# A change to a kernel

A Trainium2 kernel in Tile for eight cores. Each change is traced through the code before it is run; then its result is given, and at the end why.

## The inputs

From the reference program:

~~~python
D_MODEL = 1024
BATCH = 1
SEQ = 1024
DEPTH = 1
PLE_DIM = 256
NORM_EPS = 1e-6
S5_WIDTH = 512
S5_GROUP = 16
S5_GROUPS = S5_WIDTH // S5_GROUP
S5_STATE = 64
S5_DT_MIN = 1e-3
S5_DT_MAX = 1e-1
LRU_WIDTH = 1280
LRU_HEADS = 10
LRU_HEAD_DIM = LRU_WIDTH // LRU_HEADS
LRU_C = 8.0
CONV_WIDTH = 4
IN_SPLITS = (
    S5_WIDTH,
    2 * S5_WIDTH,
    2 * S5_WIDTH + LRU_WIDTH,
    2 * S5_WIDTH + 2 * LRU_WIDTH,
    2 * S5_WIDTH + 2 * LRU_WIDTH + D_MODEL,
)
IN_COLS = 2 * S5_WIDTH + 2 * LRU_WIDTH + 2 * D_MODEL
kernel_name = 'hybrid_s5_rglru_gated_parallel'
~~~

The reference program's inputs, by name, type and shape, before any split over the cores:

~~~text
x: bfloat16 [1, 1024, 1024]
p: bfloat16 [1, 1, 1024, 256]
g_pre: bfloat16 [1, 1024]
w_in: bfloat16 [1, 1024, 5632]
s5_a_re: bfloat16 [1, 32, 64]
s5_a_im: bfloat16 [1, 32, 64]
s5_log_dt: bfloat16 [1, 32]
s5_b_re: bfloat16 [1, 32, 64, 16]
s5_b_im: bfloat16 [1, 32, 64, 16]
s5_c_re: bfloat16 [1, 32, 16, 64]
s5_c_im: bfloat16 [1, 32, 16, 64]
s5_d: bfloat16 [1, 512]
w_glu: bfloat16 [1, 512, 1024]
w_bs: bfloat16 [1, 512, 1024]
conv_w: bfloat16 [1, 4, 1280]
conv_b: bfloat16 [1, 1280]
lru_w_a: bfloat16 [1, 10, 128, 128]
lru_b_a: bfloat16 [1, 1280]
lru_w_x: bfloat16 [1, 10, 128, 128]
lru_b_x: bfloat16 [1, 1280]
lru_lambda: bfloat16 [1, 1280]
w_bl: bfloat16 [1, 1280, 1024]
w_out: bfloat16 [1, 1024, 1024]
g_post: bfloat16 [1, 1024]
w_ple: bfloat16 [1, 256, 1024]
w_ple_gate: bfloat16 [1, 1024, 1024]
~~~

## The kernel

This version passes the check below.

~~~python
import math
from concourse import bass, mybir
from concourse.libnrt import PhysicalAddress, get_dma_mask_from_physical, logical_to_physical_core_id
from concourse.masks import make_identity
AF = mybir.ActivationFunctionType
OP = mybir.AluOpType
BF = mybir.dt.bfloat16
F32 = mybir.dt.float32
I32 = mybir.dt.int32
EPS = 1e-6
ALL = [list(range(8))]
def input_shard_spec():
    A = ("core_a", "core_b", "hbm")
    return {
        "x": (None, A, None),
        "p": (None, None, A, None),
        "s5_a_re": (None, A, None),
        "s5_a_im": (None, A, None),
        "s5_log_dt": (None, A),
        "s5_b_re": (None, A, None, None),
        "s5_b_im": (None, A, None, None),
        "s5_c_re": (None, A, None, None),
        "s5_c_im": (None, A, None, None),
        "s5_d": (None, A),
    }
def kernel(tc, ins, outs):
    nc = tc.nc
    V, S, G, PE, SP = nc.vector, nc.scalar, nc.gpsimd, nc.tensor, nc.sync
    with (
        tc.sbuf_pool(name="sb", bufs=1) as sb,
        tc.psum_pool(name="ps", bufs=1) as pp,
        tc.manual_schedule(),
    ):
        def T(shape, dt, name, **kw):
            return sb.tile(shape, dt, name=name, **kw)
        def mm(name):
            return pp.tile([128, 512], F32, name=name, tag="mm", bufs=4)
        def tp(shape, dt, name):
            return pp.tile(shape, dt, name=name, tag="tp", bufs=1)
        def TS(o, i, s1, s2, o0, o1=None, eng=None):
            if o1 is None:
                (eng or V).tensor_scalar(out=o, in0=i, scalar1=s1, scalar2=None, op0=o0)
            else:
                (eng or V).tensor_scalar(out=o, in0=i, scalar1=s1, scalar2=s2, op0=o0, op1=o1)
        def TT(o, a, b, op, eng=None):
            (eng or V).tensor_tensor(out=o, in0=a, in1=b, op=op)
        def STT(o, a, s, b, o0, o1, **kw):
            V.scalar_tensor_tensor(out=o, in0=a, scalar=s, in1=b, op0=o0, op1=o1, **kw)
        def t4(name, shape=(128, 4), dt=F32):
            return T(list(shape), dt, name)
        def bcast_last(ap, n):
            return ap.unsqueeze(len(ap.shape)).broadcast_to([*ap.shape, n])
        xo = T([128, 1024], BF, "xo")
        SP.dma_start(out=xo[:], in_=ins["x"][0])
        rows = T([32, 128], BF, "rows")
        S.dma_start(out=rows[0:8, :], in_=ins["g_pre"][0].rearrange("(k p) -> k p", p=128))
        one1 = T([128, 1], F32, "one1")
        V.memset(one1[:], 1.0)
        hT = [T([128, 9, 256], BF, f"hT{j}", tag=f"big{j}") for j in range(4)]
        for j in range(4):
            V.memset(hT[j][:, 0, :].rearrange("p (k i) -> p k i", k=2)[:, :, 125:128], 0.0)
        pv = V.partition_id()
        qv = nc.s_assert_within(V.snap(pv & 3), 0, 3)
        gv4 = nc.s_assert_within(V.snap((pv >> 2) * 4), 0, 4)
        pv8 = nc.s_assert_within(pv, 0, 7)
        vheads = (
            nc.s_assert_within(V.snap(pv + (pv >> 2)), 0, 8),
            nc.s_assert_within(V.snap((pv >> 2) * 5 + 4), 0, 9),
        )
        dmy = T([128, 1], F32, "dmy", bufs=2)
        S.activation(dmy[:], one1[:], AF.Sqrt)
        idb = T([128, 128], BF, "idb")
        make_identity(nc, idb[:])
        ioi = T([128, 137], I32, "ioi", tag="ioi")
        G.iota(ioi[:, 0:9], pattern=[[1, 9]], base=0, channel_multiplier=0)
        G.iota(ioi[:, 9:137], pattern=[[8, 128]], base=0, channel_multiplier=0)
        iof = T([128, 137], F32, "iof", tag="iof")
        G.tensor_copy(iof[:], ioi[:])
        pid = SP.partition_id()
        h0 = nc.s_assert_within(SP.snap(pid + (pid >> 2)), 0, 8)
        he_ = nc.s_assert_within(SP.snap((pid >> 2) * 5 + 4), 0, 9)
        heads = (h0, he_)
        wsb = T([128, 8, 896], BF, "wsb", tag="wsb")
        def wload(c0, n, start):
            SP.dma_start(
                out=wsb[:, :, c0:c0 + n],
                in_=ins["w_in"][0, :, bass.ds(start, n)].rearrange("(k p) n -> p k n", p=128),
            )
        wload(0, 64, pid * 64)
        wload(64, 64, pid * 64 + 512)
        wload(128, 128, h0 * 128 + 1024)
        lrow = T([80, 128], BF, "lrow")
        SP.dma_start(out=lrow[0:40, :], in_=ins["conv_w"][0].rearrange("t (h d) -> (t h) d", d=128))
        for i, nm in enumerate(("conv_b", "lru_b_a", "lru_b_x", "lru_lambda")):
            SP.dma_start(out=lrow[40 + 10 * i:50 + 10 * i, :], in_=ins[nm][0].rearrange("(h d) -> h d", d=128))
        srow = T([9, 64], BF, "srow")
        cnl = T([64, 2, 64], BF, "cnl")
        bst = T([128, 2, 4, 16], BF, "bst")
        ldt = T([128, 4], BF, "ldt")
        G.dma_start(out=ldt[:], in_=ins["s5_log_dt"][0:1, :].broadcast_to([128, 4]))
        G.dma_start(out=srow[0:4, :], in_=ins["s5_a_re"][0])
        G.dma_start(out=srow[4:8, :], in_=ins["s5_a_im"][0])
        G.dma_start(out=srow[8:9, :], in_=ins["s5_d"][0:1, :])
        hcc = tc.collective(replica_groups=ALL, shared_outs=[t[:] for t in hT], sems=4)
        cc = hcc.__enter__()
        G.dma_start(out=cnl[:, 0, :], in_=ins["s5_c_re"][0].rearrange("g c n -> (g c) n"))
        G.dma_start(out=cnl[:, 1, :], in_=ins["s5_c_im"][0].rearrange("g c n -> (g c) n"))
        sgn = T([128, 1], F32, "sgn")
        V.memset(sgn[0:64], 1.0)
        V.memset(sgn[64:128], -1.0)
        TWO_PI = 6.283185
        hpi = T([128, 1], F32, "hpi")
        V.memset(hpi[:], TWO_PI / 4)
        u2 = T([128, 4, 128], BF, "u2")
        lxp = T([128, 1028], BF, "lxp", tag="lxp")
        V.memset(lxp[:, 0:3], 0.0)
        Sx = T([128, 4, 132], BF, "Sx")
        V.memset(Sx[:, :, 0:1], 0.0)
        AE = T([128, 4, 128], F32, "AE")
        V.memset(AE[:, :, 0:1], 0.0)
        cy = T([128, 4], F32, "cy")
        V.memset(cy[:], 0.0)
        Xp = T([128, 8, 320], BF, "Xp", tag="Xp")
        Xq = T([128, 4, 576], BF, "Xq")
        G.memset(Xq[:], 0.0)
        gpt = tp([128, 8], BF, "gpt")
        PE.transpose(gpt[:], rows[0:8, :], idb[0:8, 0:8])
        gpre = T([128, 8], F32, "gpre")
        junk = T([128, 1024], BF, "junk", tag="mj")
        ss = T([128, 2], F32, "ss")
        S.activation(junk[:, 0:512], xo[:, 0:512], AF.Square, scale=1.0 / 32, accum_out=ss[:, 0:1])
        STT(junk[:, 512:1024], xo[:, 512:1024], 1.0 / 1024, xo[:, 512:1024], OP.mult, OP.mult, accum_out=ss[:, 1:2])
        ve = T([128, 1], F32, "ve")
        STT(ve[:], ss[:, 0:1], EPS, ss[:, 1:2], OP.add, OP.add)
        sq = T([128, 1], F32, "sq")
        S.activation(sq[:], ve[:], AF.Sqrt)
        S.preload_act_table_set("natural_log_exp_and_others")
        rstd = T([128, 1], F32, "rstd")
        V.reciprocal(rstd[:], sq[:])
        V.tensor_copy(gpre[:], gpt[:])
        hn = T([128, 1024], BF, "hn", tag="hn")
        hown = [T([128, 2, 128], BF, f"hown{j}", tag=f"hown{j}") for j in range(4)]
        hpss = []
        for j in range(4):
            if j % 2 == 0:
                cs = slice(j * 256, j * 256 + 512)
                TS(hn[:, cs], xo[:, cs], rstd[:], None, OP.mult)
            hps = pp.tile([128, 2, 128], BF, name="hps", tag="y", bufs=2) if j < 2 else pp.tile([128, 2, 128], BF, name="hps", tag="mm", bufs=4)
            for k in range(2):
                PE.transpose(hps[:, k, :], hn[:, j * 256 + k * 128:j * 256 + k * 128 + 128], idb[:])
            hpss.append(hps)
        for j in range(4):
            TT(hown[j][:], hpss[j][:], bcast_last(gpre[:, 2 * j:2 * j + 2], 128), OP.mult)
        def send(cc, i, dst, src, **pat):
            inc = cc.remote_dma_broadcast_einops(dst, src, remote_sem=cc.sems[i], **pat)
            cc.wait_inc(cc.sems[i], inc, acquire=[dst])
        for j in range(4):
            send(cc, j, hT[j][:, 1:9, :], hown[j][:].rearrange("p k i -> p (k i)"), repeat="R p f -> S p R f")
        hcc.__exit__(None, None, None)
        V.tensor_copy(wsb[0:1, 0, 256:257], hown[3][0:1, 0, 0:1])
        V.tensor_copy(wsb[0:1, 0, 384:640:128], hown[3][0:1, 0, 0:2])
        V.tensor_copy(wsb[0:1, 0, 640:641], hown[3][0:1, 0, 0:1])
        V.tensor_copy(bst[0:128, 0:2, 0, 0], hown[3][:, 0, 0:2])
        for hf in range(2):
            SP.dma_start(out=bst[hf * 64:hf * 64 + 64, 0], in_=ins["s5_b_re"][0].rearrange("g n c -> n g c"))
            SP.dma_start(out=bst[hf * 64:hf * 64 + 64, 1], in_=ins["s5_b_im"][0].rearrange("g n c -> n g c"))
        wload(256, 128, he_ * 128 + 1024)
        wload(640, 256, pid * 256 + 3584)
        wa = T([128, 2, 128], BF, "wa")
        wx = T([128, 2, 128], BF, "wx")
        V.tensor_copy(wa[0:1, :, 0], hown[3][0:1, 0, 0:2])
        V.tensor_copy(wx[0:1, :, 0], hown[3][0:1, 0, 0:2])
        for u in range(2):
            SP.dma_start(out=wa[:, u, :], in_=ins["lru_w_a"][0, bass.ds(heads[u], 1)].rearrange("u i j -> i (u j)"))
            SP.dma_start(out=wx[:, u, :], in_=ins["lru_w_x"][0, bass.ds(heads[u], 1)].rearrange("u i j -> i (u j)"))
        wload(384, 128, h0 * 128 + 2304)
        wload(512, 128, he_ * 128 + 2304)
        Vp = T([128, 2368], BF, "Vp")
        dt_ = t4("dt_")
        S.activation(dt_[:], ldt[:], AF.Exp)
        spp = tp([64, 9], BF, "spp")
        PE.transpose(spp[:], srow[:], idb[0:9, 0:9])
        spar = T([128, 9], F32, "spar")
        V.tensor_copy(spar[0:64], spp[:])
        V.tensor_copy(spar[64:128], spp[:])
        warm = mm("warm")
        for _ in range(4):
            PE.matmul(warm[:], lhsT=hn[:, 896:1024], rhs=hn[:, 0:512], start=True, stop=True)
        are, aim, dsk = spar[:, 0:4], spar[:, 4:8], spar[0:64, 8:9]
        zr, zi = t4("zr"), t4("zi")
        TT(zi[:], aim, dt_[:], OP.mult)
        TT(zr[:], are, dt_[:], OP.mult)
        MAGIC = 12582912.0
        fr, kq = t4("fr"), t4("kq")
        TS(fr[:], zi[:], 1.0 / (2 * math.pi), None, OP.mult)
        TS(kq[:], fr[:], MAGIC, None, OP.add)
        STT(fr[:], kq[:], MAGIC, fr[:], OP.subtract, OP.subtract)
        EE = t4("EE", (128, 9, 4))
        TT(EE[:], bcast_last(iof[:, 0:9], 4), zr[:].unsqueeze(1).broadcast_to([128, 9, 4]), OP.mult)
        frs = t4("frs")
        TS(frs[:], fr[:], sgn[:], None, OP.mult)
        th = t4("th")
        S.activation(EE[:], EE[:], AF.Exp)
        qq = T([128, 548], F32, "qq", tag="z1")
        qp = qq[:, 0:36].rearrange("p (m g) -> p m g", g=4)
        TT(qp, bcast_last(iof[:, 0:9], 4), fr[:].unsqueeze(1).broadcast_to([128, 9, 4]), OP.mult)
        lps = pp.tile([128, 80], BF, name="lps", tag="S", bufs=1)
        PE.transpose(lps[:], lrow[:], idb[0:80, 0:80])
        lpar = T([128, 8, 2], F32, "lpar")
        for u in range(2):
            V.tensor_copy(lpar[:, :, u:u + 1], lps[:].rearrange("p (i h) -> p i h", h=10)[:, :, bass.ds(vheads[u], 1)])
        lam = lpar[:, 7, :]
        nab = T([128, 2], F32, "nab")
        STT(nab[:], lam, -1.0, lam, OP.mult, OP.min)
        ee = T([128, 2], F32, "ee")
        S.activation(ee[:], nab[:], AF.Exp)
        dn, dn2 = t4("dn"), t4("dn2")
        TT(dn[:], are, are, OP.mult)
        TT(dn2[:], aim, aim, OP.mult)
        TT(dn[:], dn[:], dn2[:], OP.add)
        V.reciprocal(dn[:], dn[:])
        uu = T([128, 2], F32, "uu")
        TS(uu[:], ee[:], 1.0, None, OP.add)
        TT(
            qq[:, 36:548].rearrange("p (g b) -> p g b", g=4),
            iof[:, 9:137].unsqueeze(1).broadcast_to([128, 4, 128]), bcast_last(frs[:], 128), OP.mult,
        )
        lu = T([128, 2], F32, "lu")
        S.activation(lu[:], uu[:], AF.Ln)
        S.preload_act_table_set("silu_and_others")
        S.activation(th[:], zr[:], AF.Tanh, scale=0.5)
        cps = tp([64, 2, 64], BF, "cps")
        for j in range(2):
            PE.transpose(cps[:, j, :], cnl[:, j, :], idb[0:64, 0:64])
        for _ in range(2):
            PE.matmul(warm[:], lhsT=hn[:, 896:1024], rhs=hn[:, 0:512], start=True, stop=True)
        pq = PE.partition_id()
        q2 = nc.s_assert_within(PE.snap((pq & 3) * 2), 0, 6)
        q21 = nc.s_assert_within(PE.snap((pq & 3) * 2 + 1), 1, 7)
        ws = T([128, 548], F32, "ws", tag="z2")
        wc = T([128, 548], F32, "wc", tag="z3")
        TS(ws[:], qq[:], MAGIC, None, OP.add)
        TS(wc[:], qq[:], 0.25, MAGIC, OP.add, OP.add)
        STT(ws[:], ws[:], MAGIC, qq[:], OP.subtract, OP.subtract)
        STT(wc[:], wc[:], MAGIC, qq[:], OP.subtract, OP.subtract)
        cc_ = T([128, 2, 4, 16], F32, "cc_")
        for hf in range(2):
            S.activation(cc_[hf * 64:hf * 64 + 64].rearrange("p a g c -> p a (g c)"), cps[:], AF.Copy)
        bb_ = bst
        hba = T([128, 2, 2], F32, "hba")
        TS(hba[:], lpar[:, 5:7, :], 0.5, None, OP.mult, eng=G)
        rl = T([128, 2], F32, "rl")
        TS(rl[:], lam, -1.0, 0.0, OP.mult, OP.max, eng=G)
        den = T([128, 2], F32, "den")
        TS(den[:], uu[:], 1.0, 1e-30, OP.subtract, OP.max)
        is1 = T([128, 2], F32, "is1")
        TS(is1[:], uu[:], 1.0, None, OP.is_equal)
        TT(is1[:], is1[:], ee[:], OP.mult)
        V.reciprocal(den[:], den[:])
        G.memset(Vp[:], 0.0)
        G.memset(Xp[:], 0.0)
        msk = T([64, 4, 16], BF, "msk")
        G.memset(msk[:], 1.0)
        G.affine_select(
            out=msk[:], in_=msk[:], compare_op=OP.is_ge, fill=0.0, base=0, pattern=[[-16, 4], [0, 16]], channel_multiplier=1,
        )
        G.affine_select(
            out=msk[:], in_=msk[:], compare_op=OP.is_ge, fill=0.0, base=15, pattern=[[16, 4], [0, 16]], channel_multiplier=-1,
        )
        dfo = T([64, 32], BF, "dfo")
        TT(dfo[:], idb[0:64, 0:32], idb[0:64, 32:64], OP.add, G)
        TT(dfo[:, 0:16], dfo[:, 0:16], dfo[:, 16:32], OP.add, G)
        TS(dfo[:, 0:16], dfo[:, 0:16], dsk, None, OP.mult, eng=G)
        om = t4("om")
        TS(om[:], th[:], -1.0, 1.0, OP.mult, OP.add)
        V.reciprocal(om[:], om[:])
        em = t4("em")
        STT(em[:], th[:], 2.0, om[:], OP.mult, OP.mult)
        sn_, cs_ = T([128, 548], F32, "sn_"), T([128, 548], F32, "cs_")
        sh = t4("sh")
        S.activation(sh[:], ws[:, 4:8], AF.Sin, scale=TWO_PI / 2)
        S.activation(sn_[:], ws[:], AF.Sin, scale=TWO_PI)
        S.activation(cs_[:], wc[:], AF.Sin, scale=-TWO_PI, bias=hpi[:])
        dgw = T([128, 8, 128], BF, "dgw")
        S.activation(AE[:, :, 1:128], bcast_last(EE[:, 8, :], 127), AF.Copy)
        zer = T([128, 256], BF, "zer")
        V.memset(zer[:], 0.0)
        swp = T([128, 128], BF, "swp", tag="swp")
        V.tensor_copy(swp[:, 0:64], idb[:, 64:128])
        V.tensor_copy(swp[:, 64:128], idb[:, 0:64])
        TT(lu[:], lu[:], ee[:], OP.mult, G)
        TT(lu[:], lu[:], den[:], OP.mult, G)
        TT(lu[:], lu[:], is1[:], OP.add, G)
        sp4 = T([128, 2], F32, "sp4")
        TT(sp4[:], lu[:], rl[:], OP.add, G)
        TS(sp4[:], sp4[:], 4.0, None, OP.mult, eng=G)
        nsp4 = T([128, 2], F32, "nsp4")
        TS(nsp4[:], sp4[:], -1.0, None, OP.mult, eng=G)
        Ct = cs_[:, 36:548].rearrange("p (g b) -> p g b", g=4)
        Dt = sn_[:, 36:548].rearrange("p (g b) -> p g b", g=4)
        wglu = T([128, 4, 1024], BF, "wglu")
        wbs = T([128, 4, 1024], BF, "wbs")
        wbl = T([128, 10, 1024], BF, "wbl")
        wo = T([128, 8, 1024], BF, "wo")
        po = T([128, 256], BF, "po")
        gpost = T([128, 1024], BF, "gpost")
        for t, n in ((wglu, 2), (wbs, 2), (wbl, 5), (wo, 2)):
            G.tensor_copy(t[0:1, 0:2 * n:2, 0], hT[3][0:1, 1, 0:n])
        SP.dma_start(out=po[:], in_=ins["p"][0, 0])
        for t, nm, nk in ((wglu, "w_glu", 4), (wbs, "w_bs", 4), (wbl, "w_bl", 10), (wo, "w_out", 4)):
            for k in range(0, nk, 2):
                SP.dma_start(out=t[:, k:k + 2], in_=ins[nm][0, k * 128:(k + 2) * 128, :].rearrange("(k p) n -> p k n", p=128))
        a2s = T([128, 1024], BF, "a2s", tag="a2s")
        a2l = T([128, 1024], BF, "a2l", tag="mj")
        a2g = T([128, 8, 2, 128], BF, "a2g")
        a2e = T([128, 256], BF, "a2e", tag="iof")
        ens = T([128, 2], F32, "ens")
        r2s = T([128, 8, 128], BF, "r2s")
        r2l = T([128, 8, 128], BF, "r2l")
        r2g = T([128, 8, 2, 128], BF, "r2g")
        r2e = T([128, 8, 256], BF, "r2e")
        rns = T([128, 8, 2], F32, "rns")
        def proj_part(ps, c0, h, ks):
            for k in ks:
                PE.matmul(
                    ps[:], lhsT=wsb[:, k, c0:c0 + 128],
                    rhs=hT[k // 2][:, 1 + 4 * h:5 + 4 * h, (k % 2) * 128:(k % 2) * 128 + 128],
                    start=(k == 0), stop=(k == 7),
                )
        def proj(c0, h, name):
            ps = mm(name)
            proj_part(ps, c0, h, range(8))
            return ps
        def quarter(ps, c0, off, fresh):
            for k in range(8):
                PE.matmul(
                    ps[:, off:off + 256], lhsT=wsb[:, k, c0:c0 + 128],
                    rhs=hT[k // 2][:, bass.ds(q21, 2), (k % 2) * 128:(k % 2) * 128 + 128],
                    start=(fresh and k == 0), stop=(k == 7), skip_group_check=True,
                )
        first = {}
        for ks in (range(2), range(2, 4), range(4, 6), range(6, 8)):
            for c0, h in ((0, 0), (0, 1), (128, 0), (128, 1)):
                if (c0, h) not in first:
                    first[c0, h] = mm("pf")
                proj_part(first[c0, h], c0, h, ks)
        cm = t4("cm")
        STT(cm[:], sh[:], -2.0, sh[:], OP.mult, OP.mult)
        PR, PI = t4("PR", (128, 9, 4)), t4("PI", (128, 9, 4))
        TT(PI[:], EE[:], sn_[:, 0:36].rearrange("p (m g) -> p m g", g=4), OP.mult)
        am = t4("am", (128, 2, 4))
        TT(am[:, 0, :], em[:], cm[:], OP.mult)
        TT(PR[:], EE[:], cs_[:, 0:36].rearrange("p (m g) -> p m g", g=4), OP.mult)
        TT(am[:, 0, :], am[:, 0, :], em[:], OP.add)
        V.tensor_copy(am[:, 1, :], PI[:, 1, :])
        TT(am[:, 0, :], am[:, 0, :], cm[:], OP.add)
        c1, c2 = t4("c1", (128, 8, 4)), t4("c2", (128, 8, 4))
        d1, d2 = t4("d1", (128, 9, 4)), t4("d2", (128, 9, 4))
        V.tensor_copy(d1[0:64], PR[0:64])
        TS(d1[64:128], PI[64:128], -1.0, None, OP.mult)
        TS(d2[0:64], PI[0:64], -1.0, None, OP.mult)
        TS(d2[64:128], PR[64:128], -1.0, None, OP.mult)
        f1, f2, f3, f4 = [T([128, 9, 4, 16], F32, f"f{i}", tag="a", bufs=4) for i in range(4)]
        def over_p(t, n):
            return t.unsqueeze(1).broadcast_to([128, n, 4, 16])
        TT(f3[:], bcast_last(d1[:], 16), over_p(cc_[:, 0], 9), OP.mult, G)
        TT(f4[:], bcast_last(d2[:], 16), over_p(cc_[:, 1], 9), OP.mult, G)
        TT(Vp[:].rearrange("q (g r) -> q g r", g=4)[:, :, 0:576].rearrange("q g (p c) -> q p g c", c=64)[:, :, :, 0:16], f3[:], f4[:], OP.add, G)
        zz = t4("zz", (128, 2, 4))
        zt1, zt2 = t4("zt1"), t4("zt2")
        TT(zz[:, 0, :], am[:, 0, :], are, OP.mult)
        TT(zt1[:], am[:, 1, :], aim, OP.mult)
        TT(zz[:, 1, :], am[:, 1, :], are, OP.mult)
        TT(zt2[:], am[:, 0, :], aim, OP.mult)
        TT(zz[:, 0, :], zz[:, 0, :], zt1[:], OP.add)
        TT(zz[:, 1, :], zz[:, 1, :], zt2[:], OP.subtract)
        TT(zz[:], zz[:], dn[:].unsqueeze(1).broadcast_to([128, 2, 4]), OP.mult)
        V.tensor_copy(c1[0:64], PR[0:64, 0:8, :])
        V.tensor_copy(c1[64:128], PI[64:128, 0:8, :])
        TS(c2[0:64], PI[0:64, 0:8, :], -1.0, None, OP.mult)
        V.tensor_copy(c2[64:128], PR[64:128, 0:8, :])
        xcc = tc.collective(
            replica_groups=ALL, shared_outs=[rns[:], r2g[:], r2e[:], r2s[:], r2l[:]], sems=5
        )
        cc = xcc.__enter__()
        def t0(h):
            ps = first[0, h]
            c0 = h * 512
            steps = ps[0:64, :].rearrange("p (b m e) -> p e m b", m=4, e=2)
            S.activation(u2[0:64, :, 64 * h:64 * h + 64], steps[:, 1], AF.Copy)
            S.activation(u2[64:128, :, 64 * h:64 * h + 64], steps[:, 0], AF.Copy)
            S.activation(a2s[64:128, c0:c0 + 512], ps[64:128, :], AF.Silu)
        def lx(h):
            S.activation(lxp[:, 3 + h * 512:515 + h * 512], first[128, h][:], AF.Copy)
        cvt = T([128, 1280], BF, "cvt", tag="cvt")
        hh = T([128, 1024], BF, "hh", tag="hh")
        hp = T([128, 2, 256], BF, "hp")
        lxe = T([128, 260], BF, "lxe", tag="ioi")
        kept = {}
        SEG = {(0, 0): (0, 512), (0, 1): (512, 512), (1, 0): (1024, 256)}
        def conv(u, h):
            o, n = SEG[u, h]
            src, c0 = (lxp, h * 512) if u == 0 else (lxe, 0)
            pc = mm("pc")
            for k in range(4):
                PE.matmul(pc[:, 0:n], lhsT=dgw[:, u * 4 + k, :], rhs=src[:, c0 + k:c0 + k + n], start=(k == 0), stop=(k == 3))
            kept["pc", u, h] = pc
        def convev(u, h):
            o, n = SEG[u, h]
            pc = kept["pc", u, h]
            if u == 0:
                TS(cvt[:, o:o + n], pc[:, 0:n], lpar[:, 4, u:u + 1], None, OP.add)
            else:
                S.activation(cvt[:, o:o + n], pc[:, 0:n], AF.Identity, bias=lpar[:, 4, u:u + 1])
        def gates(u, h, between=None):
            o, n = SEG[u, h]
            c = cvt[:, o:o + n]
            pr = mm("pr")
            PE.matmul(pr[:, 0:n], lhsT=wa[:, u, :], rhs=c, start=True, stop=True)
            if between:
                between()
            pi = mm("pi")
            PE.matmul(pi[:, 0:n], lhsT=wx[:, u, :], rhs=c, start=True, stop=True)
            thr = T([128, 512], F32, "thr", bufs=3)
            S.activation(thr[:, 0:n], pr[:, 0:n], AF.Tanh, scale=0.5, bias=hba[:, 0, u:u + 1])
            kept[u, h] = (thr, None)
            if between:
                decay(u, h)
            thi = T([128, 512], BF, "thi", bufs=3)
            S.activation(thi[:, 0:n], pi[:, 0:n], AF.Tanh, scale=0.5, bias=hba[:, 1, u:u + 1])
            kept[u, h] = (thr, thi)
        m2t = T([128, 1280], BF, "m2")
        def decay(u, h):
            n = SEG[u, h][1]
            a = T([128, 512], F32, "a", tag="a", bufs=4)
            S.activation(a[:, 0:n], kept[u, h][0][:, 0:n], AF.Exp, scale=nsp4[:, u:u + 1], bias=nsp4[:, u:u + 1])
            kept["am", u, h] = a
        def square(u, h):
            n = SEG[u, h][1]
            a = kept["am", u, h]
            aa = T([128, 512], BF, "aa", bufs=2) if u == 0 else T([128, 256], BF, "aae", tag="hown2")
            TT(aa[:, 0:n], a[:, 0:n], a[:, 0:n], OP.mult, G)
            kept["aa", u, h] = aa
        def decay2(u, h):
            n = SEG[u, h][1]
            t = T([128, 512], BF, "t", tag="t", bufs=3)
            S.activation(t[:, 0:n], kept[u, h][0][:, 0:n], AF.Tanh, scale=sp4[:, u:u + 1], bias=sp4[:, u:u + 1])
            kept["t", u, h] = t
        def decay3(u, h):
            o, n = SEG[u, h]
            STT(m2t[:, o:o + n], kept["aa", u, h][:, 0:n], 1.0, kept["t", u, h][:, 0:n], OP.add, OP.mult)
        def gxm(u, h):
            o, n = SEG[u, h]
            gx = T([128, 512], BF, "gx", tag="gx", bufs=3)
            STT(gx[:, 0:n], kept[u, h][1][:, 0:n], 1.0, cvt[:, o:o + n], OP.add, OP.mult)
            kept["gx", u, h] = gx
        def bmul(u, h):
            o, n = SEG[u, h]
            a = kept["am", u, h]
            b = T([128, 512], BF, "b", bufs=2)
            TT(b[:, 0:n], kept["gx", u, h][:, 0:n], m2t[:, o:o + n], OP.mult)
            kept["ab", u, h] = (a, b)
        def scan0(h):
            a, b = kept["ab", 0, h]
            c0 = h * 512
            V.tensor_tensor_scan(
                out=hh[:, c0:c0 + 512], data0=a[:], data1=b[:],
                initial=0.0 if h == 0 else hh[:, c0 - 1:c0], op0=OP.mult, op1=OP.add,
            )
        def scan_e():
            a, b = kept["ab", 1, 0]
            V.tensor_tensor_scan(
                out=hp[:, 0, :], data0=a[:, 0:256], data1=b[:, 0:256], initial=0.0, op0=OP.mult, op1=OP.add
            )
        def scan_p():
            V.tensor_tensor_scan(
                out=hp[:, 1, :], data0=kept["am", 1, 0][:, 0:256], data1=zer[:], initial=1.0, op0=OP.mult, op1=OP.add
            )
        def send_e():
            V.tensor_copy(ens[:], hp[:, :, 255])
            send(cc, 0, rns[:].rearrange("p r e -> p r e"), ens[:], repeat="R p f -> S p R f")
        sgs = {}
        def carry_e():
            e4 = T([128, 4, 2], F32, "e4")
            V.tensor_copy(e4[:], rns[:, bass.ds(gv4, 4), :])
            V.tensor_copy(cy[:, 1:2], e4[:, 0, 0:1])
            STT(cy[:, 2:3], e4[:, 1, 1:2], cy[:, 1:2], e4[:, 1, 0:1], OP.mult, OP.add)
            STT(cy[:, 3:4], e4[:, 2, 1:2], cy[:, 2:3], e4[:, 2, 0:1], OP.mult, OP.add)
            cyo = T([128, 1], F32, "cyo")
            V.tensor_copy(cyo[:], cy[:, bass.ds(qv, 1)])
            hx = T([128, 256], BF, "hx", tag="hown1")
            STT(hx[:], hp[:, 1, :], cyo[:], hp[:, 0, :], OP.mult, OP.add)
            TT(a2e[:], hx[:], sgs[1, 0][:, 0:256], OP.mult)
            send(cc, 2, r2e[:], a2e[:], repeat="R p f -> S p R f")
        def mgate(w, h):
            ps = proj(640 + 128 * w, h, "p3")
            S.activation(
                a2g[:, 4 * h:4 * h + 4, w, :], ps[:].rearrange("p (s i) -> p s i", i=128), AF.Tanh, scale=0.5
            )
        def lgate(u, h):
            n = SEG[u, h][1]
            if u == 0:
                ps = proj(384, h, "p2")
            else:
                ps = kept["p2e"]
            sg = T([128, 512], BF, "sg", tag="sg", bufs=3)
            tl = T([128, 512], BF, "tl", tag="tA", bufs=2)
            S.activation(tl[:, 0:n], ps[:, 0:n], AF.Tanh, scale=0.5)
            kept["sg", u, h] = (sg, tl, ps)
        def lgate2(u, h):
            n = SEG[u, h][1]
            sg, tl, ps = kept["sg", u, h]
            STT(sg[:, 0:n], tl[:, 0:n], 1.0, ps[:, 0:n], OP.add, OP.mult)
            sgs[u, h] = sg
        WX = T([128, 4, 4, 128], BF, "WX", tag="WX")
        KT = T([128, 4, 128], BF, "KT")
        V.memset(KT[0:64, 0, 0:64], 0.0)
        def s5_x():
            TT(f1[:, 0:8], bcast_last(c1[:], 16), over_p(bR[:], 8), OP.mult)
            TT(f2[:, 0:8], bcast_last(c2[:], 16), over_p(bI[:], 8), OP.mult)
            TT(Xp[:].rearrange("q p (g c) -> q p g c", g=4)[:, :, :, 0:16], f1[:, 0:8], f2[:, 0:8], OP.add)
            for hf in range(2):
                S.activation(
                    Xq[:].rearrange("q m (g c) -> q m g c", g=4)[:, :, :, hf * 64:hf * 64 + 16],
                    Xp[:, hf:8:2, :].rearrange("q p (g c) -> q p g c", g=4)[:, :, :, 0:16], AF.Copy,
                )
        def s5_xt(g, act):
            xps = pp.tile([128, 4, 128], BF, name="xps", tag="y", bufs=2)
            for m in range(4):
                PE.transpose(xps[:, m, :], Xq[:, 3 - m, 128 * g:128 * g + 128], idb[:])
            if act:
                S.activation(WX[:, g], xps[:], AF.Copy)
            else:
                V.tensor_copy(WX[:, g], xps[:])
        def s5_taps():
            kps = tp([64, 8, 16], F32, "kps")
            for g in range(4):
                PE.matmul(
                    kps[:], lhsT=Xp[:, 0, 64 * g:64 * g + 64],
                    rhs=Vp[:, 592 * g:592 * g + 512].rearrange("q (p c) -> q p c", c=64)[:, :, 0:16],
                    start=(g == 0), stop=False, skip_group_check=True,
                )
            PE.matmul(kps[:, 0, :], lhsT=idb[0:64, 0:64], rhs=dfo[:, 0:16], start=False, stop=True, skip_group_check=True)
            return kps
        def s5_taps2(kps):
            def put(r0, m0, m1, c0, p0):
                n = m1 - m0
                TT(
                    KT[r0:r0 + 64, m0:m1, c0:c0 + 64].rearrange("p m (g c) -> p m g c", g=4),
                    kps[:, p0:p0 + 2 * n - 1:2, :].unsqueeze(2).broadcast_to([64, n, 4, 16]),
                    msk[:].unsqueeze(1).broadcast_to([64, n, 4, 16]), OP.mult,
                )
            put(0, 0, 4, 64, 0)
            put(64, 0, 4, 0, 0)
            put(0, 1, 4, 0, 1)
            put(64, 0, 4, 64, 1)
        t0(0)
        t0(1)
        for j in range(4):
            TS(dgw[:, j, :], idb[:], lpar[:, j, 0:1], None, OP.mult)
        bR, bI = t4("bR", (128, 4, 16)), t4("bI", (128, 4, 16))
        b1, b2, b3, b4 = [t4(f"b{i}", (128, 4, 16)) for i in range(4)]
        zrb, zib = bcast_last(zz[:, 0, :], 16), bcast_last(zz[:, 1, :], 16)
        TT(b1[:], zrb, bb_[:, 0], OP.mult)
        TT(b2[:], zib, bb_[:, 1], OP.mult)
        TT(b3[:], zrb, bb_[:, 1], OP.mult)
        TT(b4[:], zib, bb_[:, 0], OP.mult)
        TT(bR[:], b1[:], b2[:], OP.subtract)
        TT(bI[:], b3[:], b4[:], OP.add)
        lx(0)
        lx(1)
        S.preload_act_table_set("exp_and_others")
        s5_x()
        pe_ = mm("lxE")
        for k in range(8):
            PE.matmul(
                pe_[:, 0:3], lhsT=wsb[:, k, 256:384],
                rhs=hT[k // 2][:, bass.ds(q2, 1), (k % 2) * 128 + 125:(k % 2) * 128 + 128],
                start=(k == 0), stop=(k == 7), skip_group_check=True,
            )
        quarter(pe_, 256, 3, False)
        conv(0, 0)
        convev(0, 0)
        for j in range(4):
            TS(dgw[:, 4 + j, :], idb[:], lpar[:, j, 1:2], None, OP.mult)
        S.activation(lxe[:, 0:259], pe_[:, 0:259], AF.Copy)
        conv(0, 1)
        s5_xt(0, False)
        s5_xt(1, True)
        convev(0, 1)
        conv(1, 0)
        pts = tp([128, 2, 128], BF, "pts")
        for k in range(2):
            PE.transpose(pts[:, k, :], po[:, k * 128:(k + 1) * 128], idb[:])
        s5_xt(2, False)
        s5_xt(3, True)
        convev(1, 0)
        pT = T([128, 2, 128], BF, "pT")
        S.activation(pT[:], pts[:], AF.Copy)
        gates(0, 0)
        Sps = pp.tile([128, 4, 128], F32, name="Sps", tag="S", bufs=1)
        for g in range(4):
            for m in range(4):
                PE.matmul(Sps[:, g, :], lhsT=WX[:, g, m, :], rhs=u2[:, m, :], start=(g == 0 and m == 0), stop=(m == 3), skip_group_check=True)
        Sb = T([128, 512], BF, "Sb", tag="Sb")
        Sb3 = Sb[:].rearrange("p (g b) -> p g b", g=4)
        V.tensor_copy(Sb3, Sps[:])
        kps = s5_taps()
        gates(0, 1)
        gxm(0, 0)
        wpl = T([128, 2, 1024], BF, "wpl", tag="Xp")
        SP.dma_start(out=wpl[:], in_=ins["w_ple"][0].rearrange("(k p) n -> p k n", p=128))
        z1 = T([128, 4, 128], F32, "z1", tag="z1")
        z2 = T([128, 4, 128], F32, "z2", tag="z2")
        z3 = T([128, 4, 128], F32, "z3", tag="z3")
        zt = T([128, 4, 128], BF, "zt", tag="zt")
        TT(z1[:], Ct, Sb3, OP.mult, G)
        Sw = mm("Sw")
        PE.matmul(Sw[:], lhsT=swp[:], rhs=Sb[:], start=True, stop=True)
        kept["p2e"] = pp.tile([128, 512], F32, name="p2e", tag="y", bufs=2)
        gates(1, 0, lambda: quarter(kept["p2e"], 512, 0, True))
        TT(z2[:], Dt, Sw[:].rearrange("p (g b) -> p g b", g=4), OP.mult)
        TT(z1[:], z1[:], z2[:], OP.add)
        V.tensor_tensor_scan(
            out=zt[:].rearrange("p g b -> p (g b)"), data0=AE[:].rearrange("p g b -> p (g b)"),
            data1=z1[:].rearrange("p g b -> p (g b)"), initial=0.0, op0=OP.mult, op1=OP.add,
        )
        ps00 = mm("p3")
        proj_part(ps00, 640, 0, range(4))
        Zw = mm("Zw")
        PE.matmul(Zw[:], lhsT=swp[:], rhs=zt[:].rearrange("p g b -> p (g b)"), start=True, stop=True)
        proj_part(ps00, 640, 0, range(4, 8))
        square(1, 0)
        decay2(1, 0)
        decay(0, 0)
        square(0, 0)
        decay(0, 1)
        square(0, 1)
        decay2(0, 0)
        decay2(0, 1)
        lgate(1, 0)
        S.activation(a2g[:, 0:4, 0, :], ps00[:].rearrange("p (s i) -> p s i", i=128), AF.Tanh, scale=0.5)
        TT(z3[:], Ct, zt[:], OP.mult)
        TT(z2[:], Dt, Zw[:].rearrange("p (g b) -> p g b", g=4), OP.mult)
        TT(Sx[:, :, 1:129], z3[:], z2[:], OP.subtract)
        s5_taps2(kps)
        gxm(1, 0)
        decay3(1, 0)
        gxm(0, 1)
        S.preload_act_table_set("sqrt_and_others")
        S.activation(m2t[:, 1024:1280], m2t[:, 1024:1280], AF.Sqrt, scale=0.25)
        decay3(0, 0)
        decay3(0, 1)
        S.activation(m2t[:, 0:1024], m2t[:, 0:1024], AF.Sqrt, scale=0.25)
        S.preload_act_table_set("gelu_apprx_tanh_and_others")
        scan_p()
        bmul(1, 0)
        scan_e()
        send_e()
        lgate2(1, 0)
        ps01 = proj(640, 1, "p3")
        yps = pp.tile([128, 4, 128], F32, name="yps", tag="y", bufs=2)
        for i in range(4):
            for m in range(i + 1):
                PE.matmul(yps[:, i, :], lhsT=KT[:, m, :], rhs=u2[:, i - m, :], start=(i == 0), stop=False, skip_group_check=True)
        for i in range(4):
            for g in range(4):
                PE.matmul(
                    yps[:, i, :], lhsT=Vp[:, 576 * g + 128 * i + 64:576 * g + 128 * i + 192], rhs=Sx[:, g, 0:128],
                    start=False, stop=(g == 3), skip_group_check=True,
                )
        for e in range(2):
            S.activation(
                a2s[0:64, :].rearrange("p (b i e) -> p e i b", i=4, e=2)[:, e], yps[64 * e:64 * e + 64], AF.Gelu_apprx_tanh,
            )
        S.activation(a2g[:, 4:8, 0, :], ps01[:].rearrange("p (s i) -> p s i", i=128), AF.Tanh, scale=0.5)
        send(cc, 3, r2s[:], a2s[:].rearrange("p (s i) -> p s i", i=128), rearrange="R p S f -> S p R f")
        bmul(0, 0)
        scan0(0)
        bmul(0, 1)
        scan0(1)
        lgate(0, 0)
        lgate(0, 1)
        carry_e()
        mgate(1, 0)
        gy = T([128, 4, 128], BF, "gy", tag="zt")
        sgl = T([128, 4, 128], BF, "sgl", tag="Sb")
        r2s4 = r2s[:].rearrange("p (m e) t -> p m e t", e=2)
        S.activation(gy[0:64], r2s4[0:64, :, 0, :], AF.Copy)
        S.activation(sgl[0:64], r2s4[64:128, :, 0, :], AF.Copy)
        S.activation(sgl[64:128], r2s4[64:128, :, 1, :], AF.Copy)
        V.tensor_copy(gy[64:128], r2s4[0:64, :, 1, :])
        lgate2(0, 0)
        TT(a2l[:, 0:512], sgs[0, 0][:], hh[:, 0:512], OP.mult)
        lgate2(0, 1)
        TT(a2l[:, 512:1024], sgs[0, 1][:], hh[:, 512:1024], OP.mult)
        send(cc, 4, r2l[:], a2l[:].rearrange("p (s i) -> p s i", i=128), rearrange="R p S f -> S p R f")
        mgate(1, 1)
        send(
            cc, 1, r2g[:].rearrange("p r u t -> p r (u t)"), a2g[:].rearrange("p r u t -> p r (u t)"),
            rearrange="R p S f -> S p R f",
        )
        xcc.__exit__(None, None, None)
        wpg = T([128, 8, 1024], BF, "wpg", tag="wsb")
        G.memset(wo[0:1, 4:8:2, 0:1], 0.0)
        G.memset(gpost[0:1, 0:1], 0.0)
        for k in range(4, 8, 2):
            SP.dma_start(out=wo[:, k:k + 2], in_=ins["w_out"][0, k * 128:(k + 2) * 128, :].rearrange("(k p) n -> p k n", p=128))
        SP.dma_start(out=gpost[:], in_=ins["g_post"][0:1, :].broadcast_to([128, 1024]))
        G.memset(wpg[0:1, 0:8:2, 0:1], 0.0)
        for k in range(0, 8, 2):
            SP.dma_start(
                out=wpg[:, k:k + 2],
                in_=ins["w_ple_gate"][0, k * 128:(k + 2) * 128, :].rearrange("(k p) n -> p k n", p=128),
            )
        gat = [T([128, 8, 256], BF, f"gat{n}", tag=f"big{n}") for n in range(4)]
        ys = T([128, 4, 128], BF, "ys", tag="thr", bufs=3)
        tb = [T([128, 256], BF, "tb", tag="tA", bufs=2) for _ in range(2)]
        ya = [T([128, 256], BF, "ya", tag="tB", bufs=2) for _ in range(2)]
        pgl = (
            (pp.tile([128, 512], F32, name="pb", tag="S", bufs=1), pp.tile([128, 512], F32, name="pa", tag="y", bufs=2)),
            (pp.tile([128, 512], F32, name="pb", tag="y", bufs=2), mm("pa")),
        )
        for h in range(2):
            pb_, pa = pgl[h]
            for half, dst in ((1, pb_), (0, pa)):
                for m in range(2):
                    c = half * 512 + h * 256 + m * 128
                    for k in range(4):
                        PE.matmul(
                            dst[:, m * 128:m * 128 + 128], lhsT=wglu[:, k, c:c + 128], rhs=gy[:, k, :],
                            start=(k == 0), stop=(k == 3),
                        )
            S.activation(tb[h][:], pb_[:, 0:256], AF.Tanh, scale=0.5)
            STT(ya[h][:], tb[h][:], 1.0, pa[:, 0:256], OP.add, OP.mult)
            TT(
                ys[:, 2 * h:2 * h + 2].rearrange("p m t -> p (m t)"), ya[h][:],
                sgl[:, 2 * h:2 * h + 2].rearrange("p m t -> p (m t)"), OP.mult,
            )
        S.preload_act_table_set("sqrt_and_others")
        le = T([128, 2, 1, 128], BF, "le")
        V.tensor_copy(le[:], r2e[:].rearrange("p (g q) (b t) -> p g (q b) t", g=2, b=2)[:, :, bass.ds(pv8, 1), :])
        gts = r2g[:].rearrange("p r u t -> p (r u) t")
        m1s = []
        zss = [mm("zs") for _ in range(2)]
        for kk in (range(2), range(2, 4)):
            for n in range(2):
                for k in kk:
                    for m in range(4):
                        PE.matmul(
                            zss[n][:, m * 128:m * 128 + 128], lhsT=wbs[:, k, n * 512 + m * 128:n * 512 + m * 128 + 128],
                            rhs=ys[:, k, :], start=(k == 0 and m == 0), stop=(k == 3), skip_group_check=True,
                        )
        for n in range(2):
            zs = zss[n]
            m1_ = T([128, 4, 128], BF, "m1_", tag="t", bufs=3)
            STT(m1_[:], gts[:, n * 4:n * 4 + 4, :], 1.0, zs[:].rearrange("p (m t) -> p m t", t=128), OP.add, OP.mult)
            m1s.append(m1_)
        ltile = {}
        for gq in range(2):
            for m in range(4):
                ltile[5 * gq + m] = r2l[:, 4 * gq + m, :]
            ltile[5 * gq + 4] = le[:, gq, 0, :]
        korder = [4, 9, 0, 1, 2, 3, 5, 6, 7, 8]
        mg = T([128, 8, 128], BF, "mg", tag="lxp")
        for n in range(2):
            zl = mm("zl")
            for m in range(4):
                for k in korder:
                    PE.matmul(
                        zl[:, m * 128:m * 128 + 128], lhsT=wbl[:, k, n * 512 + m * 128:n * 512 + m * 128 + 128],
                        rhs=ltile[k], start=(k == 4), stop=(k == 8),
                    )
            m2_ = T([128, 4, 128], BF, "m2_", tag="gx", bufs=3)
            STT(m2_[:], gts[:, 8 + n * 4:12 + n * 4, :], 1.0, zl[:].rearrange("p (m t) -> p m t", t=128), OP.add, OP.mult)
            TT(mg[:, n * 4:n * 4 + 4, :], m1s[n][:], m2_[:], OP.add)
        xT = [pp.tile([128, 4, 128], F32, name="xT", tag="y", bufs=2) for _ in range(2)]
        OC = (slice(0, 512), slice(512, 768), slice(768, 1024))
        ot = [mm(f"ot{i}")[:, 0:c.stop - c.start] for i, c in enumerate(OC)]
        sso = T([128, 3], F32, "sso")
        for i, cs in enumerate(OC):
            for k in range(4):
                PE.matmul(ot[i], lhsT=mg[:, k, :], rhs=wo[:, k, cs], start=(k == 0), stop=False)
        junk = T([128, 1024], BF, "junk2", tag="mj")
        og = T([128, 1024], BF, "og", tag="cvt")
        for i, cs in enumerate(OC):
            for k in range(4, 8):
                PE.matmul(ot[i], lhsT=mg[:, k, :], rhs=wo[:, k, cs], start=False, stop=(k == 7))
            S.activation(junk[:, cs], ot[i], AF.Square, scale=1.0 / 32, accum_out=sso[:, i:i + 1])
        for n in range(2):
            for k in range(4):
                c = n * 512 + k * 128
                PE.matmul(xT[n][:, k, :], lhsT=xo[:, c:c + 128], rhs=idb[:], start=(k == 0), stop=False, skip_group_check=True)
        ple = T([128, 1024], BF, "ple", tag="WX")
        pples = (mm("pple"), pp.tile([128, 512], F32, name="pple", tag="S", bufs=1))
        for n in range(2):
            for k in range(2):
                PE.matmul(pples[n][:], lhsT=pT[:, k, :], rhs=wpl[:, k, n * 512:n * 512 + 512], start=(k == 0), stop=(k == 1))
        vo = T([128, 1], F32, "vo")
        TT(og[:, OC[0]], ot[0], gpost[:, OC[0]], OP.mult)
        STT(vo[:], sso[:, 0:1], 16 * EPS, sso[:, 1:2], OP.add, OP.add)
        S.activation(vo[:], sso[:, 2:3], AF.Sqrt, bias=vo[:])
        S.preload_act_table_set("exp_and_others")
        TT(og[:, OC[1]], ot[1], gpost[:, OC[1]], OP.mult)
        ro = T([128, 1], F32, "ro")
        V.reciprocal(ro[:], vo[:])
        dro = T([128, 128], BF, "dro", tag="swp")
        TS(dro[:], idb[:], ro[:], None, OP.mult)
        TT(og[:, OC[2]], ot[2], gpost[:, OC[2]], OP.mult)
        x1 = T([128, 1024], BF, "x1", tag="hn")
        x1T = T([128, 8, 128], BF, "x1T", tag="hh")
        for n in range(2):
            for k in range(4):
                c = n * 512 + k * 128
                PE.matmul(xT[n][:, k, :], lhsT=og[:, c:c + 128], rhs=dro[:], start=False, stop=(k == 3), skip_group_check=True)
        x1p = T([128, 1024], BF, "x1p", tag="mj")
        def x1_(n):
            c2 = slice(n * 256, n * 256 + 256)
            STT(x1[:, c2], og[:, c2], ro[:], xo[:, c2], OP.mult, OP.add)
        def x1p_(n):
            c2 = slice(n * 256, n * 256 + 256)
            TT(x1p[:, c2], x1[:, c2], ple[:, c2], OP.add)
        x1_(0)
        for k in range(0, 4, 2):
            S.activation(x1T[:, k:k + 2, :], xT[0][:, k:k + 2, :], AF.Copy)
            V.tensor_copy(x1T[:, 4 + k:6 + k, :], xT[1][:, k:k + 2, :])
        for n in range(2):
            S.activation(ple[:, n * 512:n * 512 + 512], pples[n][:], AF.Copy, scale=0.5)
        x1_(1)
        x1_(2)
        x1p_(0)
        x1p_(1)
        fin = T([128, 1024], BF, "fin", tag="a2s")
        orow = outs[0][0].rearrange("(r i) d -> i r d", i=128)
        NP, W = 4, 256
        with tc.collective(
            replica_groups=ALL, shared_outs=[t[:] for t in gat], sems=NP, alternate_barrier_sems=True
        ) as cc:
            for n in range(NP):
                cs = slice(n * W, n * W + W)
                pg = mm("pg")
                for k in (0, 1, 4, 5, 2, 3, 6, 7):
                    PE.matmul(pg[:, 0:W], lhsT=x1T[:, k, :], rhs=wpg[:, k, cs], start=(k == 0), stop=(k == 7))
                tg2 = T([128, W], BF, "tg2", tag="tA", bufs=2)
                S.activation(tg2[:], pg[:, 0:W], AF.Tanh, scale=0.5)
                f_ = T([128, W], BF, "f_", tag="tB", bufs=2)
                TT(f_[:], tg2[:], ple[:, cs], OP.mult)
                TT(fin[:, cs], f_[:], x1p[:, cs], OP.add)
                if n == 0:
                    x1p_(2)
                    x1_(3)
                    x1p_(3)
            for arm in tc.SwitchCoreId([mybir.EngineType.Pool, mybir.EngineType.SP], n=128):
                r = arm.logical % 8
                node = arm.node_id_4
                def phys(rank):
                    return logical_to_physical_core_id(arm.logical - r + rank, node)
                to = PhysicalAddress.from_phys(phys(0), node_id=node)
                if r == 0:
                    cc.wait_entry_barrier(synchronizes=[])
                    total = sum(get_dma_mask_from_physical(phys(k), phys(0)).bit_count() for k in range(1, 8))
                for n in range(NP):
                    cs = slice(n * W, n * W + W)
                    g = gat[n][:]
                    if r == 0:
                        cc.wait_inc(cc.sems[n], total, acquire=[g])
                        SP.dma_start(out=orow[:, 0, cs], in_=fin[:, cs])
                        SP.dma_start(out=orow[:, 1:8, cs], in_=g[:, 1:8, :])
                    else:
                        cc.remote_dma(
                            g[:, r, :], fin[:, cs], remote_sem=cc.sems[n], pid=to.pnc, routing_id=to.rid,
                            dma_engine_mask=get_dma_mask_from_physical(phys(r), phys(0)),
                        )
~~~

## The check

Each version is built for the chip and then run in the instruction-level simulator with its race detector on. The run must end, and the outputs must be finite and agree with the reference within bounds. A version can fail by a data race, a semaphore race, a deadlock, NaN or inf, wrong values, a read of memory that it has not written, or a refusal by the build. The simulator fills memory that was never written with NaN and refuses most reads of bytes that still belong to an earlier tile. Tile gives a tile its slot at its first write; tiles of one tag take their slots in the order in which the code first writes them, while other ready work may be reordered; a deadlock over slots is found when the kernel is built. The race detector takes semaphore waits and drains, with what follows from them, as order. Queue order serves between TensorE's matmuls and transposes, except in the row-tile case below; on another engine it does not order a compute instruction's write after an earlier compute instruction's read, whatever the distance. It also counts as data races, when nothing orders them, two engines on one PSUM bank and 32-partition quadrant, reads included; two matmuls from different row tiles of one tiling mode into one bank and quadrant; and two Pool instructions in which different Q7 cores both read or both write the same 16 partitions, the cores being counted from each operand's start partition. A wait on an engine's compute instruction covers its earlier compute instructions. Most reads of SBUF or PSUM bytes last written under another tensor's name are refused, padding included.

## Change 1, to the kernel above

~~~diff
--- before.py
+++ after.py
@@ -449,10 +449,12 @@
         def decay3(u, h):
             o, n = SEG[u, h]
             STT(m2t[:, o:o + n], kept["aa", u, h][:, 0:n], 1.0, kept["t", u, h][:, 0:n], OP.add, OP.mult)
-        def gxm(u, h):
+        def gxm(u, h, eng=V):
             o, n = SEG[u, h]
             gx = T([128, 512], BF, "gx", tag="gx", bufs=3)
-            STT(gx[:, 0:n], kept[u, h][1][:, 0:n], 1.0, cvt[:, o:o + n], OP.add, OP.mult)
+            eng.scalar_tensor_tensor(
+                out=gx[:, 0:n], in0=kept[u, h][1][:, 0:n], scalar=1.0, in1=cvt[:, o:o + n], op0=OP.add, op1=OP.mult
+            )
             kept["gx", u, h] = gx
         def bmul(u, h):
             o, n = SEG[u, h]
@@ -484,12 +486,17 @@
             e4 = T([128, 4, 2], F32, "e4")
             V.tensor_copy(e4[:], rns[:, bass.ds(gv4, 4), :])
             V.tensor_copy(cy[:, 1:2], e4[:, 0, 0:1])
+            yield
             STT(cy[:, 2:3], e4[:, 1, 1:2], cy[:, 1:2], e4[:, 1, 0:1], OP.mult, OP.add)
+            yield
             STT(cy[:, 3:4], e4[:, 2, 1:2], cy[:, 2:3], e4[:, 2, 0:1], OP.mult, OP.add)
+            yield
             cyo = T([128, 1], F32, "cyo")
             V.tensor_copy(cyo[:], cy[:, bass.ds(qv, 1)])
+            yield
             hx = T([128, 256], BF, "hx", tag="hown1")
             STT(hx[:], hp[:, 1, :], cyo[:], hp[:, 0, :], OP.mult, OP.add)
+            yield
             TT(a2e[:], hx[:], sgs[1, 0][:, 0:256], OP.mult)
             send(cc, 2, r2e[:], a2e[:], repeat="R p f -> S p R f")
         def mgate(w, h):
@@ -608,8 +615,6 @@
         kps = s5_taps()
         gates(0, 1)
         gxm(0, 0)
-        wpl = T([128, 2, 1024], BF, "wpl", tag="Xp")
-        SP.dma_start(out=wpl[:], in_=ins["w_ple"][0].rearrange("(k p) n -> p k n", p=128))
         z1 = T([128, 4, 128], F32, "z1", tag="z1")
         z2 = T([128, 4, 128], F32, "z2", tag="z2")
         z3 = T([128, 4, 128], F32, "z3", tag="z3")
@@ -625,11 +630,11 @@
             out=zt[:].rearrange("p g b -> p (g b)"), data0=AE[:].rearrange("p g b -> p (g b)"),
             data1=z1[:].rearrange("p g b -> p (g b)"), initial=0.0, op0=OP.mult, op1=OP.add,
         )
-        ps00 = mm("p3")
-        proj_part(ps00, 640, 0, range(4))
+        ps00 = pp.tile([128, 512], F32, name="p3", tag="S", bufs=1)
+        proj_part(ps00, 640, 0, range(7))
         Zw = mm("Zw")
         PE.matmul(Zw[:], lhsT=swp[:], rhs=zt[:].rearrange("p g b -> p (g b)"), start=True, stop=True)
-        proj_part(ps00, 640, 0, range(4, 8))
+        proj_part(ps00, 640, 0, range(7, 8))
         square(1, 0)
         decay2(1, 0)
         decay(0, 0)
@@ -639,49 +644,62 @@
         decay2(0, 0)
         decay2(0, 1)
         lgate(1, 0)
-        S.activation(a2g[:, 0:4, 0, :], ps00[:].rearrange("p (s i) -> p s i", i=128), AF.Tanh, scale=0.5)
         TT(z3[:], Ct, zt[:], OP.mult)
         TT(z2[:], Dt, Zw[:].rearrange("p (g b) -> p g b", g=4), OP.mult)
         TT(Sx[:, :, 1:129], z3[:], z2[:], OP.subtract)
+        decay3(1, 0)
+        gxm(1, 0)
+        gxm(0, 1, G)
         s5_taps2(kps)
-        gxm(1, 0)
-        decay3(1, 0)
-        gxm(0, 1)
         S.preload_act_table_set("sqrt_and_others")
         S.activation(m2t[:, 1024:1280], m2t[:, 1024:1280], AF.Sqrt, scale=0.25)
-        decay3(0, 0)
-        decay3(0, 1)
-        S.activation(m2t[:, 0:1024], m2t[:, 0:1024], AF.Sqrt, scale=0.25)
+        for h in range(2):
+            decay3(0, h)
+            S.activation(m2t[:, h * 512:h * 512 + 512], m2t[:, h * 512:h * 512 + 512], AF.Sqrt, scale=0.25)
         S.preload_act_table_set("gelu_apprx_tanh_and_others")
+        bmul(1, 0)
         scan_p()
-        bmul(1, 0)
         scan_e()
+        bmul(0, 0)
         send_e()
         lgate2(1, 0)
         ps01 = proj(640, 1, "p3")
         yps = pp.tile([128, 4, 128], F32, name="yps", tag="y", bufs=2)
         for i in range(4):
-            for m in range(i + 1):
-                PE.matmul(yps[:, i, :], lhsT=KT[:, m, :], rhs=u2[:, i - m, :], start=(i == 0), stop=False, skip_group_check=True)
-        for i in range(4):
             for g in range(4):
                 PE.matmul(
                     yps[:, i, :], lhsT=Vp[:, 576 * g + 128 * i + 64:576 * g + 128 * i + 192], rhs=Sx[:, g, 0:128],
-                    start=False, stop=(g == 3), skip_group_check=True,
+                    start=(i == 0 and g == 0), stop=False, skip_group_check=True,
                 )
+        for i in range(4):
+            for m in range(i + 1):
+                PE.matmul(yps[:, i, :], lhsT=KT[:, m, :], rhs=u2[:, i - m, :], start=False, stop=(m == i), skip_group_check=True)
         for e in range(2):
             S.activation(
                 a2s[0:64, :].rearrange("p (b i e) -> p e i b", i=4, e=2)[:, e], yps[64 * e:64 * e + 64], AF.Gelu_apprx_tanh,
             )
-        S.activation(a2g[:, 4:8, 0, :], ps01[:].rearrange("p (s i) -> p s i", i=128), AF.Tanh, scale=0.5)
+        for h, ps in ((0, ps00), (1, ps01)):
+            S.activation(a2g[:, 4 * h:4 * h + 4, 0, :], ps[:].rearrange("p (s i) -> p s i", i=128), AF.Tanh, scale=0.5)
         send(cc, 3, r2s[:], a2s[:].rearrange("p (s i) -> p s i", i=128), rearrange="R p S f -> S p R f")
-        bmul(0, 0)
+        wpl = T([128, 2, 1024], BF, "wpl", tag="Xp")
+        G.memset(wpl[0:1, 0, 0:1], 0.0)
+        SP.dma_start(out=wpl[:], in_=ins["w_ple"][0].rearrange("(k p) n -> p k n", p=128))
         scan0(0)
         bmul(0, 1)
-        scan0(1)
         lgate(0, 0)
         lgate(0, 1)
-        carry_e()
+        scan0(1)
+        carry = carry_e()
+        next(carry)
+        lgate2(0, 0)
+        next(carry)
+        TT(a2l[:, 0:512], sgs[0, 0][:], hh[:, 0:512], OP.mult)
+        next(carry)
+        lgate2(0, 1)
+        next(carry)
+        next(carry)
+        TT(a2l[:, 512:1024], sgs[0, 1][:], hh[:, 512:1024], OP.mult)
+        next(carry, None)
         mgate(1, 0)
         gy = T([128, 4, 128], BF, "gy", tag="zt")
         sgl = T([128, 4, 128], BF, "sgl", tag="Sb")
@@ -690,10 +708,6 @@
         S.activation(sgl[0:64], r2s4[64:128, :, 0, :], AF.Copy)
         S.activation(sgl[64:128], r2s4[64:128, :, 1, :], AF.Copy)
         V.tensor_copy(gy[64:128], r2s4[0:64, :, 1, :])
-        lgate2(0, 0)
-        TT(a2l[:, 0:512], sgs[0, 0][:], hh[:, 0:512], OP.mult)
-        lgate2(0, 1)
-        TT(a2l[:, 512:1024], sgs[0, 1][:], hh[:, 512:1024], OP.mult)
         send(cc, 4, r2l[:], a2l[:].rearrange("p (s i) -> p s i", i=128), rearrange="R p S f -> S p R f")
         mgate(1, 1)
         send(
~~~

### Trace

1. The diff, in order:
 - `gxm` gains `eng=V` and calls `eng.scalar_tensor_tensor`; tag `gx`, bufs=3.
 - `carry_e` gains five `yield`s; it touches `e4`, `cy`, `cyo`, `hx`, `a2e` and semaphore 2.
 - The `wpl` tile (tag `Xp`) and its load leave their place after `gxm(0, 0)`.
 - `ps00` moves from tag `mm` to PSUM tag `S` (bufs=1); `Zw` now stands between k=6 and k=7.
 - The tanh of `ps00` moves behind the gelu; `decay3(1, 0)`, `gxm(1, 0)` and `gxm(0, 1, G)` come before `s5_taps2`.
 - The Sqrt of `m2t[:, 0:1024]` splits into two halves; `bmul(1, 0)` precedes `scan_p()`; `bmul(0, 0)` precedes `send_e()`.
 - The `yps` matmuls swap: the `Vp` terms first, `KT` after.
 - `wpl` returns after send 3 with a Pool memset in front of its load.
 - The gate products and `a2l` interleave with the carry generator.

2. `gxm(0, 1, G)`. Operands are `kept[0, 1][1]` (thi, bf16 SBUF), `cvt[:, 512:1024]` (bf16 SBUF) and `gx` (bf16 SBUF). No PSUM operand goes to Pool, which the Trainium skill's PSUM page forbids. Does Pool take this instruction form? The Trainium skill names elementwise work on GpSimd as slower but not illegal; it does not list this form for Pool. The printed operands break no rule, so a small risk of refusal remains.

3. Ordering of that Pool write. First writes of `gx`: (0,0) by V, (1,0) by V, (0,1) by Pool: three slots, three tiles, none reused yet. `cvt[:, 512:1024]` comes from V in `convev(0, 1)`, and thi from ACT in `gates(0, 1)`; both precede, and Tile puts waits on Pool. `bmul(0, 1)` on V reads the result, a tracked cross-engine dependency. All operands start at partition 0 across 128 partitions, so core k keeps to 16k..16k+15. The next `gx` tile, `m2_` for n=0, takes the slot of gx(1,0), read by `bmul(1, 0)` long before. `og` (tag `cvt`) must now wait for Pool's read also, and it is released by that accessor. Nothing is unordered.

4. The `S` bank. Its tiles run `lps`, `Sps`, `ps00`, then `pb` and a `pple`. `Sps` has one reader, `V.tensor_copy(Sb3, Sps[:])`, traced before `ps00`. V reaches that copy without needing anything from `ps00`, so PE's wait ends. `ps00` is read by ACT after the gelu, and `pb` is written only after the exchange. Could the gelu depend on something behind `ps00`? It needs `yps`, which needs `KT`, `Sx` and `Vp`, none of which uses `S`. No cycle.

5. The `mm` rotation with `ps00` gone: pr00, pi00, pr01, pi01, Sw, pr10, pi10, Zw, ps01, p2(0,0), p2(0,1), p3(1,0), p3(1,1), pa. `Zw` reuses pi01, read by ACT in `gates(0, 1)`. `ps01` reuses `Sw`, read by V's first `z2`. The two p2 reuse pr10 and pi10, read by ACT. p3(1,0) reuses `Zw`, read by V's second `z2`; p3(1,1) reuses `ps01`, whose tanh stands earlier on ACT; `pa` reuses p2(0,0), read by `lgate2(0, 0)` on V. Every freeing read stands earlier than the claim.

6. `proj_part(ps00, 640, 0, range(7))` sets start at k=0; `range(7, 8)` does k=7 with stop. Between them `Zw` writes an `mm` bank, so its first_mm clears other bits only. The eight products are complete.

7. `yps` flags. First trip i=0, g=0: start, output 128 partitions, columns 0:128. The Trainium skill's PSUM page says first_mm clears the whole 2 KiB bank over the quadrants written, so columns 128:512 have clear bits. i=1, g=0: no start, bits clear, overwrite; g=1..3 add. Last: i=3, g=3 reads `Vp` columns 1728+384+64=2176 to 2304, inside 2368. Then `KT`: i=0 m=0 adds with stop; i=3 runs m=0..3 and stops at m=3. All sums are 4 + (i+1) terms, as before. One question is whether `KT` is complete: `put` fills everything except `KT[0:64, 0, 0:64]`, which is memset. Closed.

8. The split Sqrt. h=0: `decay3` writes `m2t[:, 0:512]`, ACT takes its root. h=1: V writes 512:1024 while ACT may be on 0:512; disjoint. `bmul(0, 0)` reads 0:512 after the root. The Sqrt stays inside `sqrt_and_others`, and the two remaining tanh after the gelu use the same set in which the `ps01` tanh already ran.

9. `b` has bufs=2: b(1,0) slot 0, b(0,0) slot 1, b(0,1) slot 0. The third needs `scan_e()` done, which V issues earlier. `scan_p` reads `a` and `zer` only, so swapping it with `bmul(1, 0)` is neutral.

10. `wpl`, 4096 bytes in the 5120-byte `Xp` slot. Its first write is now the Pool memset, after the release of `Xp`, whose last readers are the `Xq` copies on ACT and `s5_taps` on PE, all earlier. The load overwrites the whole tile and waits on the memset as a tracked write after write. Consumers come only at `pples`. If Pool is held behind send 3, that send needs only ACT's gelu, and no core's gelu waits on `wpl`.

11. The generator. Does every part run? Call 1: `e4`, cy[1]. Call 2: cy[2]. Call 3: cy[3]. Call 4: `cyo`. Call 5: `hx`. Call 6, `next(carry, None)`: `a2e` and the send; the exhausted generator returns None. Six calls against five yields. `cc` is the enclosing variable, still the exchange collective. Send order stays 0, 3, 2, 4, 1 on every core.

12. What is interleaved: `lgate2(0, 0)` and `lgate2(0, 1)` need their `tl` and PSUM tiles, written by the `lgate` calls ahead. V's read of each p2 bank follows ACT's tanh because `tl` carries that dependency. `sg` has three tiles in three slots. `tl(0,1)` takes the slot of `tl(1,0)`, read by `lgate2(1, 0)`. `a2l` second half needs `scan0(1)`, traced before. V waits at `e4` for all ranks' `ens`, sent before any such wait. Closed.

13. Forecast: no unordered pair, cycle or missing term follows from the printed lines. The riskiest new access is Pool's write of gx(0,1), closed by its own slot and the tracked wait before `bmul(0, 1)`; what remains is the unlisted legality of that form on Pool.

Verdict before the run: it passes the check (chance of passing: 83 in 100).

### Result

The version was refused by the build.

~~~text
ValueError: I-741: Engine Pool is invalid for TensorScalarPtr instruction. Must be DVE. A scalar_tensor_tensor runs only on the Vector engine (DVE), and the compiler refuses the program. Use nc.vector.scalar_tensor_tensor
~~~

## Trying a fix

The message says that Pool was given a TensorScalarPtr instruction, which only DVE takes; it names `scalar_tensor_tensor`. Step 2 raised that question and left it open. The change made `gxm` call `eng.scalar_tensor_tensor`, and `gxm(0, 1, G)` is its only call with `G`; `gxm(0, 0)` and `gxm(1, 0)` keep V, and every other use goes through `STT`, fixed to V. A repair that keeps the work on Pool has to compute (thi + 1) * cvt there in forms that it takes. `TS` and `TT` already run there, on `dfo` for example. Splitting only the Pool branch keeps the work off V and leaves the two V calls as they were.

~~~diff
--- before.py
+++ after.py
@@ -453,7 +453,9 @@
             o, n = SEG[u, h]
             gx = T([128, 512], BF, "gx", tag="gx", bufs=3)
-            eng.scalar_tensor_tensor(
-                out=gx[:, 0:n], in0=kept[u, h][1][:, 0:n], scalar=1.0, in1=cvt[:, o:o + n], op0=OP.add, op1=OP.mult
-            )
+            if eng is V:
+                STT(gx[:, 0:n], kept[u, h][1][:, 0:n], 1.0, cvt[:, o:o + n], OP.add, OP.mult)
+            else:
+                TS(gx[:, 0:n], kept[u, h][1][:, 0:n], 1.0, None, OP.add, eng=eng)
+                TT(gx[:, 0:n], gx[:, 0:n], cvt[:, o:o + n], OP.mult, eng)
             kept["gx", u, h] = gx
         def bmul(u, h):
~~~

Pool now gets an add with an immediate and a two-input multiply, both forms it already runs. The multiply works in place on `gx`, from partition 0, so each core keeps its own partitions, and `bmul(0, 1)` waits for it. No tile or slot is added. The sum is rounded to bf16 once more, at most about one part in 512, beside a thi already in bf16. A fault elsewhere in the change, hidden by the refusal, is the larger risk. Chance of passing: 88 in 100.

The patched version passed the check.

The run confirms that the build accepts the patched version and that its outputs stay within the bounds; it was not run on a chip. The patch cures the fault and adds no ordering beyond its own two steps. It gives up the single fused instruction and adds one bf16 rounding. "both forms it already runs" is too wide: the kernel's printed `tensor_scalar` calls on Pool use mult and max, none add.

## Why change 1 failed

The engine is part of an instruction's legality: this kind is accepted on the Vector engine alone, whatever its operands. The rule comes from the build's message. Before the change the lines were protected by the helper `STT`, which names `V` and takes no engine argument. Dtypes, memories, slots and ordering play no part.

On a chip. The build refuses this version, so no program exists and nothing reaches a chip.

The trace in hindsight. Step 2 went wrong. It came to the very line, asked "Does Pool take this instruction form?", and then let the absence of a rule decide: "The printed operands break no rule, so a small risk of refusal remains." Legal operands do not make an instruction legal on every engine that does elementwise work.

The printed code gave the warning. The helpers `TS` and `TT` take `eng=None` and send work to Pool in many places, while `STT` is written as `V.scalar_tensor_tensor` with no engine argument, and every `scalar_tensor_tensor` of the passing kernel goes through it. That is a sign, not a rule, but it called for more weight than a forecast of 83 leaves.

Step 5 stops its `mm` list at `pa`, although the later tiles of that tag also shift in the rotation once `ps00` is gone. Step 4 says that none of `KT`, `Sx` and `Vp` uses `S`, yet `Sx` derives from `Sps` through `Sb`; since `Sps` is read before `ps00` claims the slot, its conclusion of no cycle stands. Neither gap caused the refusal, and the patched version passed with both placements unchanged.

To carry over. When a change moves an instruction to Pool, check that the instruction itself, not only its operands, is accepted there: `scalar_tensor_tensor` runs only on the Vector engine, while a `tensor_scalar` and a `tensor_tensor` computing the same expression were built on Pool.
